# A change to a kernel

A Trainium2 kernel in raw Bass. Each change is traced through the code before it is run; then its result is given, and at the end why.

## The inputs

From the reference program:

~~~python
D_MODEL = 1024
BATCH = 1
SEQ = 128
DEPTH = 1
DEC_BATCH = 1
DEC_SEQ = 512
PAST_LEN = 128
GRID_W = 64
HG_HEADS = 4
HG_DK = 128
HG_DV = 128
HG_CHUNK = 64
DA_HEADS = 4
DA_DQK = 64
DA_DV = 2 * DA_DQK
Q_BLOCK = 128
N_EXPERTS = 16
EC_CAPACITY = 2
D_FF_EXPERT = 1024
ROPE_BASE = 10000.0
EPS = 1e-6
HG_W = HG_HEADS * HG_DK
HG_WV = HG_HEADS * HG_DV
DA_WQK = DA_HEADS * 2 * DA_DQK
DA_WV = DA_HEADS * DA_DV
SPLIT_SIZES = (HG_W, HG_W, HG_W, HG_WV, HG_WV, DA_WQK, DA_WQK, DA_WV, 2 * D_MODEL)
N_IN = sum(SPLIT_SIZES)
kernel_name = 'hybrid_hgrn2_diffattn_ec_moe_diffusion_step'
_drawn_inputs = setup_inputs
def setup_inputs(seed: int = 0) -> dict:
    key = jax.random.key(seed)
    ks = jax.random.split(key, 26)
    def nrm(k, shape, s):
        return jax.random.normal(k, shape, jnp.float32) * s
    D = D_MODEL
    return {
        'x_prompt': nrm(ks[0], (BATCH, SEQ, D), 1.0),
        'x_sample': nrm(ks[1], (DEC_BATCH, DEC_SEQ, D), 1.0),
        'cache_k': nrm(ks[2], (DEC_BATCH, DEPTH, PAST_LEN, DA_HEADS, 2, DA_DQK), 1.0),
        'cache_v': nrm(ks[3], (DEC_BATCH, DEPTH, PAST_LEN, DA_HEADS, DA_DV), 1.0),
        'state_hgrn': nrm(ks[4], (DEC_BATCH, DEPTH, 2, HG_HEADS, HG_DK, HG_DV), 0.5),
        'c': nrm(ks[5], (DEC_BATCH, D), 1.0),
        'c_ctx': nrm(ks[6], (D,), 1.0),
        'norm1_w': 1.0 + nrm(ks[7], (DEPTH, D), 0.02),
        'norm2_w': 1.0 + nrm(ks[8], (DEPTH, D), 0.02),
        'w_mod': nrm(ks[9], (DEPTH, D, 6 * D), 0.5 * D ** -0.5),
        'b_mod': nrm(ks[10], (DEPTH, 6 * D), 0.02),
        'w_in': nrm(ks[11], (DEPTH, D, N_IN), D ** -0.5),
        'b_gate': nrm(ks[12], (DEPTH, 2 * D), 0.02),
        'hgrn_lb_logits': nrm(ks[13], (2, DEPTH + 1, HG_W), 0.1),
        'hgrn_norm_w': 1.0 + nrm(ks[14], (DEPTH, HG_HEADS, HG_DV), 0.02),
        'qk_norm_w': 1.0 + nrm(ks[15], (DEPTH, 2, DA_DQK), 0.02),
        'diff_lambda': nrm(ks[16], (DEPTH, 4, DA_DQK), 0.1),
        'diff_subln_w': 1.0 + nrm(ks[17], (DEPTH, DA_DV), 0.02),
        'w_branch_hgrn': nrm(ks[18], (DEPTH, HG_WV, D), HG_WV ** -0.5),
        'w_branch_attn': nrm(ks[19], (DEPTH, DA_WV, D), DA_WV ** -0.5),
        'w_out': nrm(ks[20], (DEPTH, D, D), D ** -0.5),
        'router_w': nrm(ks[21], (DEPTH, D, N_EXPERTS), D ** -0.5),
        'w_exp_gate': nrm(ks[22], (DEPTH, N_EXPERTS, D, D_FF_EXPERT), D ** -0.5),
        'w_exp_up': nrm(ks[23], (DEPTH, N_EXPERTS, D, D_FF_EXPERT), D ** -0.5),
        'w_exp_down': nrm(ks[24], (DEPTH, N_EXPERTS, D_FF_EXPERT, D), D_FF_EXPERT ** -0.5),
    }
def setup_inputs(seed=0):
    import zlib
    import numpy as np
    out = dict(_drawn_inputs(seed))
    spreads = {}
    factors = {'cache_k': 3.467,
     'cache_v': 2.863,
     'state_hgrn': 8.0,
     'norm1_w': 3.01,
     'norm2_w': 8.0,
     'b_gate': 8.0,
     'hgrn_norm_w': 8.0,
     'qk_norm_w': 2.776,
     'diff_lambda': 7.664,
     'diff_subln_w': 25.076}
    for name, (base, spread) in spreads.items():
        noise = np.random.default_rng([zlib.crc32(name.encode()), seed]).standard_normal(out[name].shape)
        drawn = base * np.exp(spread * noise) if base else spread * noise
        out[name] = jnp.asarray(drawn.astype(out[name].dtype))
    for name, factor in factors.items():
        out[name] = (out[name] * factor).astype(out[name].dtype)
    return out
~~~

## The kernel

This version passes the check below. Parts that the changes do not touch are left out, as marked.

~~~python
from contextlib import ExitStack
import concourse.bass as bass
from concourse import mybir
# ... lines 4 to 9 stand in the diff
AX_X = mybir.AxisListType.X
P = 128
D = 1024
KD = D // P
NCTX, NLAT, NPAST = 128, 512, 128
T = NCTX + NLAT
NT = T // P
H = 4
# ... lines 18 to 21 left out
EPS = 1e-6
SCALE = DQK ** -0.5
LAM_INIT = 0.2
# ... lines 25 to 37 stand in the diff
        def sem(name):
            return ctx.enter_context(nc.semaphore(name))
        N_ARENA = 30680
        arena = ctx.enter_context(nc.sbuf_tensor("arena", [P, N_ARENA], F32))[:, :]
        top = [0]
        def take(n):
            a = arena[:, top[0]:top[0] + n]
            top[0] += n
            assert top[0] <= N_ARENA, (top[0], N_ARENA)
            return a
        NRAW = 3
# ... lines 49 to 55 left out
        oh = sg_flat.rearrange("p (h t) -> p h t", h=H)
        oa = take(2560).rearrange("p (h t) -> p h t", h=H)
        mg = arena[:, o_vso + 2560:o_vso + 7680].rearrange("p (c t) -> p c t", c=8)
        const = take(K_N)
        o_st = top[0] - 512
# ... lines 61 to 67 stand in the diff
        sel = const[:, K_SEL:K_SEL + 384].rearrange("p (w n) -> p w n", w=3)
        at = [0]
        def col(n):
# ... lines 71 to 75 left out
        bgate = col(16)
# ... lines 77 to 81 left out
        subln8 = take(1)
# ... lines 83 to 94 left out
        mx = take(2)
        nm, zz = [take(2) for _ in range(2)], [take(2) for _ in range(2)]
        rz = [take(2) for _ in range(3)]
        mix = take(1)
        sso, rso = take(1), take(1)
# ... lines 100 to 105 stand in the diff
        xt = [part(0, 1024), part(1024, 1024)]
        sq1 = part(2048, 1024)
        hf = part(3072, 1024).rearrange("p (k t) -> p k t", k=KD)
        qT = part(0, 2560).rearrange("p (h t) -> p h t", h=H)
        kT = part(2560, 2560).rearrange("p (h t) -> p h t", h=H)
# ... lines 111 to 115 left out
        onb = part(11776, 128)
# ... lines 117 to 131 left out
        SC = part(9600, 768).rearrange("p (d j e) -> p d j e", d=2, j=3)
# ... lines 133 to 135 left out
        gate = part(0, 10240).rearrange("p (c t) -> p c t", c=16)
# ... lines 137 to 171 left out
        Wh = [ctx.enter_context(nc.sbuf_tensor(f"w_hi{s}", [P, 2048], F32R))[:, :] for s in range(NHL)]
        Wl = [ctx.enter_context(nc.sbuf_tensor(f"w_lo{s}", [P, 2048], F32R))[:, :] for s in range(NHL)]
        act_hi = ctx.enter_context(nc.sbuf_tensor("act_hi", [P, KD, T], F32R))[:, :, :]
        act_lo = ctx.enter_context(nc.sbuf_tensor("act_lo", [P, KD, T], F32R))[:, :, :]
# ... lines 176 to 181 left out
        def pair(n):
            return PS[:, 1024 * n:1024 * n + 1024]
        def bank(b):
            return PS[:, 512 * b:512 * b + 512]
        xpsum = pair(3).rearrange("p (k t) -> p k t", k=KD)[:, :, 0:CAP]
        def as2(a):
            return a.rearrange("p (b t) -> p b t", b=2)[:, :, 0:320]
        def halves(a):
            return a.rearrange("p (b t) -> p b t", b=2)
        full = [sem(f"psum_full{n}") for n in range(4)]
        free = [sem(f"psum_free{n}") for n in range(4)]
        ledger = [0] * 4
        USE = {}
        def use(key, pr, units=2, beside=0):
            assert key not in USE
            USE[key] = (pr, ledger[pr] - beside, ledger[pr] + units, units)
            ledger[pr] += units
        PIECES, RAWNO, SPLITNO, RELEASE = [], {}, {}, {}
        def piece(key, srcs, split=True):
            RAWNO[key] = len(PIECES)
            if split:
                SPLITNO[key] = len(SPLITNO)
            PIECES.append((key, srcs, split))
        def rows(w, c0, n, k0, k):
            return w[k0 * P:(k0 + k) * P, c0:c0 + n].rearrange("(k p) n -> p k n", p=P)
        def mod_pieces(j):
            for s in range(2):
                piece(("mod", j, s), [(0, 512, 4, rows(w_mod, 512 * j, 512, 4 * s, 4))], split=False)
        ITER = [(h, i) for h in range(H) for i in range(NT)]
        NI = len(ITER)
        STEPS = []
        for j in range(4):
            mod_pieces(j)
            STEPS.append(("mod", j))
# ... lines 216 to 261 stand in the diff
                if h + 1 < H and lv in (3, 5):
                    STEPS.append(("f", h + 1, lv // 2 - 1))
                if h + 1 < H and lv in (4, 6):
# ... lines 265 to 294 stand in the diff
        for j in LATE[2:]:
            mod_pieces(j)
            STEPS.append(("mod", j))
        STEPS.append(("top",))
        def modpair(j):
            return 3 if 6 <= j < 10 else 2
        for st in STEPS:
# ... lines 302 to 337 left out
            elif k in ("o", "oT"):
                use(st, 3)
            elif k == "states":
                h = st[1]
                use(("kT", h, 0), 3)
                use(("kT", h, 1), 3)
# ... lines 344 to 350 stand in the diff
                use(("my", c), 2 * (c % 2) + 1)
            elif k == "h2T":
                if st[1] < NT:
                    use(("h2T", st[1]), 3 if st[1] % 2 == 0 else 1)
# ... lines 355 to 359 left out
        def filled(eng, key):
            eng.wait_ge(full[USE[key][0]], USE[key][2])
        def release(ins, key):
            return ins.then_inc(free[USE[key][0]], USE[key][3])
        def begin(pe, key):
            if USE[key][1]:
                pe.wait_ge(free[USE[key][0]], USE[key][1])
        def wrote(ins, key):
            return ins.then_inc(full[USE[key][0]], USE[key][3])
        s_small = sem("s_small")
        s_late = sem("s_late")
        s_raw = [sem(f"s_raw{s}") for s in range(NRAW)]
        s_hi, s_lo = sem("s_hi"), sem("s_lo")
        s_wused = sem("s_wused")
        s_rused = sem("s_rused")
        s_x = [sem("s_xin0"), sem("s_xin1")]
        s_sq1, s_r1, s_xn, s_hf, s_hh, s_hl = (sem(n) for n in ("s_sq1", "s_r1", "s_xn", "s_hf", "s_hh", "s_hl"))
        s_cond, s_mrow, s_lbe, s_lame = sem("s_cond"), sem("s_mrow"), sem("s_lbe"), sem("s_lame")
        s_neg = sem("s_neg")
        s_pool = sem("s_pool")
        s_v = sem("s_v")
        s_sqq, s_rdq, s_rq, s_qr = sem("s_sqq"), sem("s_rdq"), sem("s_rq"), sem("s_qr")
        s_nm, s_p, s_A, s_AT = sem("s_nm"), sem("s_p"), sem("s_A"), sem("s_AT")
        s_sqo, s_ro = sem("s_sqo"), sem("s_ro")
        s_pv, s_onb, s_oaT, s_oa = sem("s_pv"), sem("s_onb"), sem("s_oaT"), sem("s_oa")
        s_sig, s_f, s_ln, s_sub, s_e, s_qk, s_attn = (sem(n) for n in ("s_sig", "s_f", "s_ln", "s_sub", "s_e", "s_qk", "s_attn"))
        s_qsilu, s_ksum = sem("s_qsilu"), sem("s_ksum")
        s_eb, s_ebl, s_ksb, s_qb, s_S, s_so = (sem(n) for n in ("s_eb", "s_ebl", "s_ksb", "s_qb", "s_S", "s_so"))
        s_sq5, s_rd5, s_r5, s_og, s_tl = sem("s_sq5"), sem("s_rd5"), sem("s_r5"), sem("s_og"), sem("s_tl")
        s_oth, s_otl, s_mgh, s_mgl, s_mg = (sem(n) for n in ("s_oth", "s_otl", "s_mgh", "s_mgl", "s_mg"))
        s_x1in, s_x1, s_sq2, s_r2, s_xn2, s_h2, s_rm, s_re, s_aff = (
            sem(n) for n in ("s_x1in", "s_x1", "s_sq2", "s_r2", "s_xn2", "s_h2", "s_rm", "s_re", "s_aff"))
        s_xrow = [sem("s_xrow0"), sem("s_xrow1")]
        s_gi, s_gt, s_kc = sem("s_gi"), sem("s_gt"), sem("s_kc")
# ... lines 394 to 399 stand in the diff
        s_icp, s_gath, s_xgT, s_xgf, s_xgh, s_xgl = (sem(n) for n in ("s_icp", "s_gath", "s_xgT", "s_xgf", "s_xgh", "s_xgl"))
        s_gt_e, s_up, s_dn, s_silu, s_a, s_aT, s_afc, s_ahi, s_alo, s_y, s_scat, s_gcp = (sem(n) for n in (
            "s_gt_e", "s_up", "s_dn", "s_silu", "s_a", "s_aT", "s_afc", "s_ahi", "s_alo", "s_y", "s_scat", "s_gcp"))
        rawfill = {}
        count = [0] * NRAW
        for n, (key, srcs, split) in enumerate(PIECES):
# ... lines 406 to 408 left out
        for key, srcs, split in PIECES:
            if not split:
                modno[key] = len(modno) + 1
        used, nw, nr = {}, 0, 0
        for key, _, _ in PIECES:
# ... lines 414 to 420 left out
            elif k in ("tok", "out"):
                if key[2] == 0:
                    nw += 1
                    used[key] = (s_wused, nw)
                else:
                    used[key] = (full[2], USE[(k, key[1], 4)][2])
            elif k == "f":
                used[key] = (full[1], USE[("f", key[1], 1)][2])
# ... lines 429 to 435 stand in the diff
        def landed(eng, key):
            eng.wait_ge(s_raw[RAWNO[key] % NRAW], rawfill[key])
        def rawv(key):
            return raw[RAWNO[key] % NRAW]
        def hl(key):
# ... lines 441 to 472 stand in the diff
        @block.sync
        def _(sp):
            small = [
                (const, A["const"]),
                (cols, A["cols"]),
# ... lines 478 to 481 left out
            for dst, src in small[0:2]:
                sp.dma_start(dst, src).then_inc(s_small, 16)
            def load(n):
                key, srcs, split = PIECES[n]
                if n >= NRAW:
                    old = PIECES[n - NRAW][0]
                    if old in SPLITNO:
                        sp.wait_ge(s_lo, SPLITNO[old] + 1)
                    else:
                        sp.wait_ge(*used[old])
                for off, cols, k, src in srcs:
                    dst = raw[n % NRAW][:, off:off + cols * k].rearrange("p (k n) -> p k n", k=k)
                    sp.dma_start(dst, src).then_inc(s_raw[n % NRAW], 16)
# ... lines 495 to 498 left out
            def load_brow(j):
                sp.dma_start((brow11 if j == 11 else brow)[0:1, :], A["b_mod"][0:1, 512 * j:512 * j + 512]).then_inc(s_brow11 if j == 11 else s_brow, 16)
# ... lines 501 to 505 left out
            for dst, src in small[2:]:
                sp.dma_start(dst, src).then_inc(s_late, 16)
# ... lines 508 to 512 left out
            for n in range(8, len(PIECES) - 1):
                if n == out_at["nk"]:
                    sp.wait_ge(s_qr, 2 * NT)
                    sp.dma_start(new_k[0, 0].rearrange("t h m d -> t (h m d)"), kctx).then_inc(s_nk, 16)
                    for d in range(2):
                        sp.dma_start(state0[:, d], A["state_hgrn"][0, 0, d].rearrange("h k e -> k h e")).then_inc(s_st0, 16)
# ... lines 519 to 528 stand in the diff
                        sp.dma_start(x1[:, i, :], x_tile[i]).then_inc(s_x1in, 16)
                    sp.dma_start(router, A["router_w"][0].rearrange("(k p) e -> p k e", p=P)).then_inc(s_x1in, 16)
            filled(sp, ("g1", 5, 1))
            load_brow(10)
            load_brow(11)
# ... lines 534 to 541 left out
            def epiece(w, e, k, slot):
                src = w[bass.ds(e, 1), bass.ts(k, 2 * P), :].rearrange("a (k p) n -> p (a k) n", p=P)
                sp.dma_start(eraw[slot].rearrange("p (k n) -> p k n", k=2), src).then_inc(s_er[slot], 16)
# ... lines 545 to 547 left out
            for n in range(8):
                if n == NRE - NRAW:
                    sp.wait_ge(s_lo, len(SPLITS))
                    sp.wait_ge(*used[("mod", LATE[-1], 1)])
# ... lines 552 to 574 left out
        def _(pool):
# ... lines 576 to 637 left out
        def _(act):
# ... lines 639 to 649 left out
            def hi(key):
                n, w = SPLITNO[key], width(key)
                landed(act, key)
                if n >= NHL:
                    act.wait_ge(*used[SPLITS[n - NHL]])
                a.activation(hl(key)[0][:, 0:w], rawv(key)[:, 0:w], ACT.Copy).then_inc(s_hi, 1)
            def evac(dst, key, func=ACT.Copy, src=None, **kw):
                filled(act, key)
                release(a.activation(dst, src, func, **kw), key)
            def da_exp(n):
                h, i = ITER[n]
                nk = 640 if i else 128
                act.wait_ge(s_nm, n + 1)
                for m in range(2):
                    filled(act, ("s", n, m))
# ... lines 665 to 674 stand in the diff
                        for c in range(2):
                            evac(G1[:, c, 512 * (j - 4):512 * (j - 3)], ("g1", j, c), src=bank(4))
                    if j in (10, 11):
                        act.wait_ge(s_mgl, 8)
                        evac(G2s[0:CAP, 512 * (j - 10):512 * (j - 9)], ("g2", j), src=bank(4)[0:CAP, :])
                elif k == "xT":
                    i = st[1]
                    act.wait_ge(s_hf, i + 1)
                    a.activation(act_hi[:, :, P * i:P * i + P], hf, ACT.Copy).then_inc(s_hh, 1)
                    if i + 2 < NT:
                        square_x(i + 2)
                elif k == "tok" and st[2] == 1:
                    g = st[1]
                    for i in range(NT):
                        key = ("tok", g, i)
                        if g < 2:
# ... lines 691 to 693 left out
                            a.activation(sqq, bank(i), ACT.Square).then_inc(s_sqq, 1)
# ... lines 695 to 702 left out
                elif k == "qkT":
                    act.wait_ge(s_hl, NT)
# ... lines 705 to 707 left out
                elif k == "da":
# ... lines 709 to 717 left out
                    if 0 <= n - 1 < NI:
# ... lines 719 to 721 left out
                        a.activation(sqo, bank(6)[:, 0:P], ACT.Square, scale=rz[(n - 1) % 3][:, 0:1], accum_out=sso).then_inc(s_sqo, 1)
                    if 0 <= n < NI:
                        nk = 640 if ITER[n][1] else 128
                        if n:
                            act.wait_ge(s_pv, n)
# ... lines 727 to 734 stand in the diff
                        act.wait_ge(s_scan, h)
                        filled(act, ("diag", h - 1))
                    evac(halves(Fb[:, d, :]), st, ACT.Sigmoid, src=as2(pair(d)))
# ... lines 738 to 744 left out
                elif k == "lev":
                    h, lv = st[1], st[2]
                    act.wait_ge(s_sub, LEVELS * h + lv + 1)
                    a.activation(E[lv % 2], E[lv % 2], ACT.Exp).then_inc(s_e, 1)
                elif k == "prep":
                    h = st[1]
                    act.wait_ge(s_qk, LEVELS * (h + 1))
# ... lines 752 to 760 left out
                elif k == "sq":
                    h = st[1]
                    filled(act, ("o", h))
                    a.activation(sq5, pair(3)[:, 0:T], ACT.Square).then_inc(s_sq5, 1)
# ... lines 765 to 781 stand in the diff
                        act.wait_ge(s_mg, 8)
                        for c in range(8):
                            a.activation(act_hi[:, c, :], mg[:, c, :], ACT.Copy).then_inc(s_mgh, 1)
# ... lines 785 to 795 left out
            def xhi(e):
                act.wait_ge(s_xgf, e + 1)
                a.activation(xh, xgt3, ACT.Copy).then_inc(s_xgh, 1)
            def ahi(e):
                act.wait_ge(s_aT, e + 1)
                a.activation(ah, xpsum, ACT.Copy).then_inc(s_ahi, 1)
# ... lines 802 to 814 left out
            def ehi_at(e, j):
                act.wait_ge(s_er[(j + 2) % NRE], (e * 2 + (j - 4) // 6 + 1) * 16)
                act.wait_ge(s_eu, e * 12 + (j - 6))
                a.activation(Wh[(j + 2) % NHL], eraw[(j + 2) % NRE], ACT.Copy).then_inc(s_eh, 1)
# ... lines 819 to 838 left out
        def _(dve):
# ... lines 840 to 851 left out
            def lo(key):
                n, w = SPLITNO[key], width(key)
                dve.wait_ge(s_hi, n + 1)
                h_, l_ = hl(key)
                v.tensor_tensor(l_[:, 0:w], rawv(key)[:, 0:w], h_[:, 0:w].bitcast(F32), ALU.subtract).then_inc(s_lo, 1)
# ... lines 857 to 870 left out
            def norm_q(g, i):
# ... lines 872 to 878 left out
                release(v.tensor_tensor(q3, bank(i).rearrange("p (g e) -> p g e", g=8), r, ALU.mult), ("tok", g, i))
                read(("tok", g, i))
                dve.wait_ge(free[i // 2], USE[("tok", g, i)][2])
# ... lines 882 to 902 left out
            def da_comb(n):
                nk = 640 if ITER[n][1] else 128
                dve.wait_ge(free[1], USE[("s", n, 1)][2])
                dve.wait_ge(free[0], USE[("s", n, 0)][2])
# ... lines 907 to 910 left out
                v.scalar_tensor_tensor(out=p0, in0=p1, scalar=mix, in1=p0, op0=ALU.mult, op1=ALU.add).then_inc(s_A, 1)
                own(s_A)
# ... lines 913 to 919 stand in the diff
                return a.rearrange("p (g b) -> p g b", b=128 >> lv)
            def part_of(a, lv, second):
                half = 64 >> lv
                b = blocks(a, lv)
                return b[:, :, half:2 * half] if second else b[:, :, 0:half]
            def sub(h, lv):
                half = 64 >> lv
# ... lines 927 to 934 left out
                v.tensor_tensor(part_of(e[:, 1, :], lv, 1), rb, b[:, :, half:2 * half], ALU.subtract).then_inc(s_sub, 1)
                own(s_sub)
            def place(h, lv):
                nb, half = 1 << lv, 64 >> lv
                for d in range(2):
                    filled(dve, ("lev", h, lv, d))
                    out = attn.rearrange("p (c g b) -> p c g b", c=NT, g=nb)
# ... lines 942 to 948 stand in the diff
            link(v.tensor_tensor(lbt[:, :, 0, :], lbl[:, :, 0, :], lbs, ALU.subtract))
            v.tensor_tensor(lbt[:, :, 1, :], lbl[:, :, 1, :], lbs, ALU.subtract).then_inc(s_lbt, 1)
# ... lines 951 to 954 left out
            v4 = lamv.rearrange("p (a b) e -> p a b e", b=2)
            link(v.tensor_tensor(lamp, v4[:, :, 0, :], v4[:, :, 1, :], ALU.mult))
# ... lines 957 to 966 stand in the diff
                    release(v.tensor_tensor(modc[:, 4 * j:4 * j + 4, :], src, bcol[:, 4 * j:4 * j + 4].unsqueeze(2).broadcast_to([P, 4, 2]),
                                            ALU.add), ("modcol", j))
                    read(("modcol", j))
                    if j in (3, 9):
                        dve.wait_ge(free[modpair(j)], USE[("modcol", j)][2])
                        a_, n_, q0 = (A1, n1c, 8) if j == 3 else (A2, n2c, 32)
                        link(v.scalar_tensor_tensor(out=a_, in0=modc[:, q0:q0 + 8, :], scalar=1.0,
                                                    in1=n_.unsqueeze(2).broadcast_to([P, 8, 2]), op0=ALU.add, op1=ALU.mult))
                elif k == "xT":
# ... lines 976 to 978 left out
                    if i:
                        dve.wait_ge(s_hh, i)
                        dve.wait_ge(s_hl, i)
# ... lines 982 to 984 left out
                    dve.wait_ge(free[3], USE[("xT", i)][2])
# ... lines 986 to 990 left out
                    v.tensor_tensor(act_lo[:, :, P * i:P * i + P], hf, act_hi[:, :, P * i:P * i + P].bitcast(F32),
                                    ALU.subtract).then_inc(s_hl, 1)
# ... lines 993 to 1000 left out
                elif k == "da":
                    n_ = st[1]
                    if n_ == -1:
                        v.tensor_scalar(subln8, subln, 1.0 - LAM_INIT, None, ALU.mult).then_inc(s_tbl, 1)
# ... lines 1005 to 1049 left out
                elif k == "lev":
# ... lines 1051 to 1058 left out
                    half = 64 >> lv
# ... lines 1060 to 1090 left out
                elif k == "states":
# ... lines 1092 to 1094 left out
                    for d in range(2):
                        filled(dve, ("U", h, d))
                        U = bank(4 + d).rearrange("p (s e) -> p s e", s=4)
                        v.tensor_copy(SO[:, d, :], U[:, 0, :]).then_inc(s_so, 1)
                        own(s_so)
                        for j in range(3):
                            c = 1 + j if d == 0 else 4 - j
                            at = P * c + (P - 1 if d == 0 else 0)
                            old = state0[:, d, h, :] if j == 0 else SC[:, d, j - 1, :]
# ... lines 1104 to 1109 left out
                elif k == "sq":
# ... lines 1111 to 1119 left out
                    dve.wait_ge(free[3], USE[("o", h)][2])
                    v.tensor_tensor(g3, g3, sg[:, h], ALU.mult).then_inc(s_og, 1)
                    own(s_og)
                elif k == "mrg":
                    c = st[1]
                    if c == 0:
                        for q in range(8):
                            dve.wait_ge(s_oth, q + 1)
                            v.tensor_tensor(act_lo[:, q, :], (oh, oa)[q // 4][:, q % 4, :], act_hi[:, q, :].bitcast(F32),
                                            ALU.subtract).then_inc(s_otl, 1)
                            own(s_otl)
# ... lines 1131 to 1136 stand in the diff
                    filled(dve, ("my", c))
                    release(v.tensor_tensor(halves(mt[1]), as2(pair(USE[("my", c)][0])), halves(gate[:, 8 + c, :]), ALU.mult), ("my", c))
                    read(("my", c))
                    for b in ("mx", "my"):
                        dve.wait_ge(free[USE[(b, c)][0]], USE[(b, c)][2])
# ... lines 1142 to 1149 left out
                elif k == "out" and st[2] == 1:
                    nh = st[1]
                    if nh == 0:
                        dve.wait_ge(s_x1in, 16 * (NT + 1))
                        dve.wait_ge(free[2], USE[("g1", 5, 1)][2])
                    for i in range(NT):
# ... lines 1156 to 1159 left out
                        dve.wait_ge(free[i // 2], USE[("out", nh, i)][2])
# ... lines 1161 to 1163 left out
                elif k == "h2T":
# ... lines 1165 to 1169 left out
                    if i < NT:
# ... lines 1171 to 1174 left out
                        h2_, pr = h2[i % 2], USE[("h2T", i)][0]
# ... lines 1176 to 1275 left out
        def _(pe):
            t = nc.tensor
            def mm3(out, s, m, start, stop):
                (sh, sl), (mh, ml) = s, m
                t.matmul(out, sh, mh, start=start, stop=False)
                t.matmul(out, sh, ml, start=False, stop=False)
                return t.matmul(out, sl, mh, start=False, stop=stop)
# ... lines 1283 to 1285 left out
            def rows_group(kind, g, s):
                key = (kind, g, s)
                pe.wait_ge(s_lo, SPLITNO[key] + 1)
                wh, wl = both(key, 4)
                for i in range(NT):
                    if s == 0:
                        begin(pe, (kind, g, i))
                    for kk in range(4):
# ... lines 1294 to 1296 left out
                        tok = slice(P * i, P * i + P)
# ... lines 1298 to 1302 left out
            def columns(pr, wh, wl, a0, nk):
                for b in range(2):
                    ins = column_half(pr, b, wh, wl, a0, nk)
                return ins
            def column_half(pr, b, wh, wl, a0, nk):
                tok = slice(320 * b, 320 * b + 320)
# ... lines 1309 to 1325 left out
            for n, st in enumerate(STEPS):
                k = st[0]
                if k == "mod":
# ... lines 1329 to 1346 left out
                    else:
# ... lines 1348 to 1351 left out
                        for w_ in ((0, 1) if j < 6 else (2,)):
# ... lines 1353 to 1355 left out
                            bias = brow11 if j == 11 else brow
# ... lines 1357 to 1364 left out
                elif k == "split":
                    pe.wait_ge(s_hl, NT)
# ... lines 1367 to 1376 left out
                elif k == "da":
                    n_ = st[1]
                    if n_ == -1:
                        pe.wait_ge(free[3], USE[("qkT", 1, NT - 1)][2])
# ... lines 1381 to 1383 left out
                    if 0 <= n_ - 1 < NI:
                        h, i = ITER[n_ - 1]
                        nt = NT if i else 1
                        if n_ >= 2:
                            pe.wait_ge(s_onb, n_ - 1)
                        pe.wait_ge(free[2], USE[("AT", n_ - 1)][2])
                        for j in range(nt):
                            hs = slice(P * h, P * h + P)
# ... lines 1392 to 1409 stand in the diff
                    wh, wl = (w[:, 1024 * d:1024 * d + 1024].rearrange("p (k n) -> p k n", k=8) for w in hl(("f", h)))
                    if b == 0:
                        begin(pe, ("f", h, d))
                    ins = column_half(d, b, wh, wl, 0, 8)
                    if b == 1:
                        wrote(ins, ("f", h, d))
                elif k == "pq":
                    _, h, b = st
                    pe.wait_ge(s_lo, SPLITNO[("q", h)] + 1)
                    wh, wl = both(("q", h), 8)
# ... lines 1420 to 1424 left out
                elif k == "diag":
# ... lines 1426 to 1428 left out
                    for c in range(NT):
                        tok = slice(P * c, P * c + P)
                        ins = t.matmul(pair(1)[:, tok], Fb[:, 0, tok], qh[:, tok], start=True, stop=True)
                    wrote(ins, st)
                elif k == "lev":
                    h, lv = st[1], st[2]
                    pe.wait_ge(s_qk, LEVELS * h + lv + 1)
# ... lines 1436 to 1442 left out
                elif k == "states":
# ... lines 1444 to 1451 left out
                    for d in range(2):
                        begin(pe, ("U", h, d))
                        pe.wait_ge(free[3], USE[("kT", h, d)][2])
# ... lines 1455 to 1457 left out
                elif k == "o":
# ... lines 1459 to 1462 left out
                    pe.wait_ge(free[2], USE[("U", h, 1)][2])
                    for c in range(NT):
                        tok = slice(P * c, P * c + P)
# ... lines 1466 to 1472 left out
                elif k == "oT":
                    h = st[1]
                    pe.wait_ge(s_og, h + 1)
                    begin(pe, ("oT", h))
                    for c in range(NT):
# ... lines 1478 to 1489 stand in the diff
                        if c == 0:
                            pe.wait_ge(s_otl, 4 * b + 4)
                        key = ("br", b, c // 4)
                        pe.wait_ge(s_lo, SPLITNO[key] + 1)
                        wh, wl = (w[:, :, P * (c % 4):P * (c % 4) + P] for w in both(key, 4))
# ... lines 1495 to 1531 left out
            def piece_mm(pr, ready, sl, hi_, lo_, j):
                pe.wait_ge(s_el, ready)
                wh, wl = (w[sl].rearrange("p (k n) -> p k n", k=2) for w in (Wh, Wl))
# ... lines 1535 to 1585 left out
def tables():
# ... lines 1587 to 1591 left out
    for lv in range(LEVELS):
        half = 64 >> lv
        for j in range(64):
            same = s // (2 * half) == j // half
# ... lines 1596 to 1602 stand in the diff
    ang = np.stack([(tok // 64).astype(np.float32)[:, None] * f, (tok % 64).astype(np.float32)[:, None] * f], 1)
    co, si = np.cos(ang), np.sin(ang)
    co = np.stack([co, co], 2).reshape(4, P, 64)
    si = np.stack([-si, si], 2).reshape(4, P, 64)
# ... lines 1607 to 1622 left out
def kernel(**inputs):
# ... lines 1624 to 1628 left out
    arrays, A = {}, {}
    for name in _INS:
        a = _np.ascontiguousarray(inputs[name])
        arrays[f"in_{name}_dram"] = a
        A[name] = nc.dram_tensor(f"in_{name}_dram", a.shape, _mybir.dt.from_np(a.dtype), kind="ExternalInput").ap()
# ... lines 1634 to 1636 left out
    for name, a in laid.items():
        arrays[name + "_dram"] = a
        A[name] = nc.dram_tensor(name + "_dram", a.shape, F32, kind="ExternalInput").ap()
    outs = []
    for i, (shape, dtype) in enumerate(_OUTS):
        dt = _mybir.dt.from_np(_np.dtype(dtype))
        outs.append(nc.dram_tensor(f"out_{i}_dram", shape, dt, kind="ExternalOutput").ap())
# ... lines 1644 to 1646 left out
~~~

## The check

Each version is built for the chip and then run in the instruction-level simulator with its race detector on. The run must end, and the outputs must be finite and agree with the reference within bounds. A version can fail by a data race, a semaphore race, a deadlock, NaN or inf, wrong values, a read of memory that it has not written, or a refusal by the build. The simulator fills memory that was never written with NaN and refuses most reads of bytes that still belong to an earlier tile.

## Change 1, to the kernel above

~~~diff
--- before.py
+++ after.py
@@ -4,6 +4,7 @@
 F32 = mybir.dt.float32
 F32R = mybir.dt.float32r
 U32 = mybir.dt.uint32
+U8 = mybir.dt.uint8
 I32 = mybir.dt.int32
 ALU = mybir.AluOpType
 ACT = mybir.ActivationFunctionType
@@ -25,13 +26,14 @@
 LEVELS = 7
 C_HQ, C_FF, C_FB, C_HI, C_HG, C_DQ, C_DK, C_DV, C_GL = (512 * i for i in range(9))
 TOK = [C_DQ, C_DK, C_DV, C_HI, C_HG]
-K_ID, K_MASK, K_RESET, K_SEL, K_COS, K_SIN = 0, 128, 128 + 14 * 64, 1664, 2048, 2304
+K_ID, K_MASK, K_RESET, K_SEL, K_COS, K_SIN = 0, 128, 352, 992, 1376, 1632
 K_N = K_SIN + 256
 K_COLS = 245
 def fused_step(nc, A, outs):
     y_prompt, y_sample, new_k, new_v, new_state = outs
     xn_rows = nc.dram_tensor("xn_rows", (T, D), F32, kind="Internal").ap()
     y_rows = nc.dram_tensor("y_rows", (T, D), F32, kind="Internal").ap()
+    gl_raw = nc.dram_tensor("gl_raw", (16, P, T), F32, kind="Internal").ap()
     w_in, w_mod = A["w_in"][0], A["w_mod"][0]
     x_tile = [A["x_prompt"][0]] + [A["x_sample"][0, i * P:(i + 1) * P, :] for i in range(4)]
     with ExitStack() as ctx:
@@ -61,7 +63,7 @@
         take(512)
         cols = take(K_COLS)
         ident = const[:, K_ID:K_ID + 128]
-        masks = const[:, K_MASK:K_MASK + 14 * 64].rearrange("p (d l j) -> p d l j", d=2, l=LEVELS)
+        masks = const[:, K_MASK:K_MASK + 224].bitcast(U8).rearrange("p (d l j) -> p d l j", d=2, l=LEVELS)
         reset = const[:, K_RESET:K_RESET + T]
         cosT = const[:, K_COS:K_COS + 256].rearrange("p (i e) -> p i e", i=4)
         sinT = const[:, K_SIN:K_SIN + 256].rearrange("p (i e) -> p i e", i=4)
@@ -100,6 +102,7 @@
         ss5, rs5 = take(5), take(5)
         rmx, rzz, rrz = take(5), take(5), take(5)
         mrow = take(512)
+        gst = [take(320) for _ in range(2)]
         state0 = arena[:, o_st:o_st + 1024].rearrange("p (d h e) -> p d h e", d=2, h=H)
         def part(base, n):
             return X[:, base:base + n]
@@ -216,46 +219,83 @@
         for i in range(NT):
             STEPS.append(("xT", i))
         STEPS.append(("split",))
+        def gl_piece(c):
+            piece(("gl", c), [(0, 256, 8, rows(w_in, C_GL + 256 * c, 256, 0, 8))])
+        def head_pieces(h):
+            piece(("f", h), [(0, 128, 8, rows(w_in, C_FF + 128 * h, 128, 0, 8)), (1024, 128, 8, rows(w_in, C_FB + 128 * h, 128, 0, 8))])
+            piece(("q", h), [(0, 128, 8, rows(w_in, C_HQ + 128 * h, 128, 0, 8))])
+        def br_piece(b, n):
+            w = A[("w_branch_hgrn", "w_branch_attn")[b]][0]
+            piece(("br", b, n), [(0, 512, 4, rows(w, 512 * n, 512, 0, 4))])
+        def out_piece(n, s):
+            piece(("out", n, s), [(0, 512, 4, rows(A["w_out"][0], 512 * n, 512, 4 * s, 4))])
+        def split(*key):
+            STEPS.append(("sp", key))
         for g in range(5):
             for s in range(2):
                 piece(("tok", g, s), [(0, 512, 4, rows(w_in, TOK[g], 512, 4 * s, 4))])
-                STEPS.append(("tok", g, s))
-                if s == 0 and g in (1, 2):
-                    STEPS.append(("qkT", g - 1))
+        for c in range(5):
+            gl_piece(c)
+        head_pieces(0)
+        head_pieces(1)
+        gl_piece(5)
+        head_pieces(2)
+        mod_pieces(6)
+        gl_piece(6)
+        head_pieces(3)
+        mod_pieces(7)
+        gl_piece(7)
+        br_piece(0, 0)
+        br_piece(1, 0)
+        mod_pieces(8)
+        br_piece(0, 1)
+        mod_pieces(9)
+        mod_pieces(4)
+        br_piece(1, 1)
+        mod_pieces(5)
+        for n in range(2):
+            for s in range(2):
+                out_piece(n, s)
+        order = [k for k, _, sp in PIECES if sp]
+        for key in order[0:2]:
+            split(*key)
+        for n in range(10):
+            g, s = n // 2, n % 2
+            split(*order[n + 2])
+            STEPS.append(("tok", g, s))
+            if s == 0 and g in (1, 2):
+                STEPS.append(("qkT", g - 1))
+        def half(k, pr):
+            STEPS.append(("gl", k // 2, k % 2, pr))
+        def drain(k):
+            STEPS.append(("glv", k // 2, k % 2))
+        at_da = {2: ("gl", 2), 6: ("gl", 3), 10: ("gl", 4), 14: ("f", 0), 18: ("q", 0)}
         STEPS.append(("da", -1))
         for n in range(NI + 2):
             STEPS.append(("da", n))
-        def head_pieces(h):
-            piece(("f", h), [(0, 128, 8, rows(w_in, C_FF + 128 * h, 128, 0, 8)), (1024, 128, 8, rows(w_in, C_FB + 128 * h, 128, 0, 8))])
-            piece(("q", h), [(0, 128, 8, rows(w_in, C_HQ + 128 * h, 128, 0, 8))])
-        def gl_piece(c):
-            piece(("gl", c), [(0, 256, 8, rows(w_in, C_GL + 256 * c, 256, 0, 8))])
-        head_pieces(0)
-        head_pieces(1)
-        mod_pieces(6)
-        head_pieces(2)
-        mod_pieces(7)
-        head_pieces(3)
-        mod_pieces(8)
-        gl_piece(0)
-        gl_piece(1)
-        mod_pieces(9)
-        gl_piece(2)
-        gl_piece(3)
-        mod_pieces(4)
-        gl_piece(4)
-        gl_piece(5)
-        mod_pieces(5)
-        gl_piece(6)
-        gl_piece(7)
+            if 1 <= n - 1 <= 20:
+                drain(n - 2)
+            if n in at_da:
+                split(*at_da[n])
+            if 1 <= n <= 20:
+                half(n - 1, 3)
         def projections(h):
             return [("pf", h, 0, 0), ("pf", h, 0, 1), ("pf", h, 1, 0), ("pf", h, 1, 1), ("pq", h, 0), ("pq", h, 1)]
-        STEPS += projections(0)[0:2] + [("f", 0, 0)] + projections(0)[2:4] + [("f", 0, 1)] + projections(0)[4:6]
+        split("f", 1)
+        STEPS += projections(0)[0:2] + [("f", 0, 0)] + projections(0)[2:4] + [("f", 0, 1)]
+        split("q", 1)
+        STEPS += projections(0)[4:6]
         STEPS += [("fa", 0, 0), ("fa", 0, 1), ("q", 0)]
+        split("gl", 5)
         STEPS += [("pre", 0), ("diag", 0)]
+        LEVEL_SPLITS = {(0, 4): ("f", 2), (0, 6): ("q", 2), (1, 0): ("gl", 6), (1, 4): ("f", 3), (1, 6): ("q", 3), (2, 0): ("gl", 7),
+                        (2, 4): ("br", 0, 0), (2, 6): ("br", 1, 0), (3, 0): ("br", 0, 1)}
         for h in range(H):
             todo = projections(h + 1) if h + 1 < H else []
+            k0 = 20 + 4 * h
             for lv in range(LEVELS):
+                if (h, lv) in LEVEL_SPLITS:
+                    split(*LEVEL_SPLITS[h, lv])
                 STEPS.append(("lev", h, lv))
                 if todo:
                     STEPS.append(todo.pop(0))
@@ -265,30 +305,44 @@
                     STEPS.append(("fa", h + 1, lv // 2 - 2))
                 if lv == 0:
                     if h:
-                        STEPS += [("sq", h - 1), ("oT", h - 1)]
+                        STEPS.append(("sq", h - 1))
+                        drain(k0 - 1)
+                        STEPS.append(("oT", h - 1))
                     STEPS.append(("dattn", h))
+            if h + 1 < H:
+                half(k0, 1)
             STEPS.append(("prep", h))
             if h + 1 < H:
+                drain(k0)
                 STEPS.append(("q", h + 1))
-            STEPS += [("mod", 6 + h), ("states", h), ("o", h)]
+            STEPS.append(("mod", 6 + h))
+            if h + 1 < H:
+                half(k0 + 1, 1)
+                drain(k0 + 1)
+            STEPS.append(("states", h))
+            if h + 1 < H:
+                half(k0 + 2, 1)
+                drain(k0 + 2)
+            STEPS.append(("o", h))
             if h + 1 < H:
                 STEPS += [("pre", h + 1), ("diag", h + 1)]
+                half(k0 + 3, 0)
             else:
-                STEPS += [("sq", h), ("oT", h)]
+                STEPS += [("mod", 4), ("sq", h), ("oT", h)]
         LATE = [4, 5, 10, 11]
         for c in range(8):
-            STEPS.append(("gl", 2 * c))
-            STEPS.append(("gl", 2 * c + 1))
-            if c in (1, 3):
-                STEPS.append(("mod", LATE[c // 2]))
-        for c in range(8):
-            if c % 4 == 0:
-                for b, w in enumerate((A["w_branch_hgrn"][0], A["w_branch_attn"][0])):
-                    piece(("br", b, c // 4), [(0, 512, 4, rows(w, 512 * (c // 4), 512, 0, 4))])
             STEPS.append(("mrg", c))
+            if c == 3:
+                split("br", 1, 1)
+                split("out", 0, 0)
+                STEPS.append(("mod", 5))
         for n in range(2):
             for s in range(2):
-                piece(("out", n, s), [(0, 512, 4, rows(A["w_out"][0], 512 * n, 512, 4 * s, 4))])
+                if (n, s) == (0, 0):
+                    split("out", 0, 1)
+                    split("out", 1, 0)
+                if (n, s) == (0, 1):
+                    split("out", 1, 1)
                 STEPS.append(("out", n, s))
         for i in range(NT + 1):
             STEPS.append(("h2T", i))
@@ -344,7 +398,11 @@
                 use(("U", h, 0), 2, 1)
                 use(("U", h, 1), 2, 1, 1)
             elif k == "gl":
-                use(st, st[1] % 2)
+                pr = st[3]
+                if pr == 3:
+                    use(("gl", st[1], st[2]), pr)
+                else:
+                    use(("gl", st[1], st[2]), pr, 1, 1)
             elif k == "mrg":
                 c = st[1]
                 use(("mx", c), 2 * (c % 2))
@@ -394,6 +452,8 @@
         s_nk, s_nv, s_st, s_yrow, s_yout = (sem(n) for n in ("s_nk", "s_nv", "s_st", "s_yrow", "s_yout"))
         s_st0, s_go = sem("s_st0"), sem("s_go")
         s_brow, s_brow11, s_lbt, s_scan = sem("s_brow"), sem("s_brow11"), sem("s_lbt"), sem("s_scan")
+        s_gst = [sem("s_gst0"), sem("s_gst1")]
+        s_gin = [sem(f"s_gin{c}") for c in range(8)]
         s_icq, s_xgm, s_rt, s_ebl2, s_tbl = (sem(n) for n in ("s_icq", "s_xgm", "s_rt", "s_ebl2", "s_tbl"))
         s_er = [sem(f"s_er{s}") for s in range(NRE)]
         s_eh, s_el, s_eu = sem("s_eh"), sem("s_el"), sem("s_eu")
@@ -429,7 +489,8 @@
             elif k == "q":
                 used[key] = (full[0], USE[key][2])
             elif k == "gl":
-                used[key] = (full[1], USE[("gl", 2 * key[1] + 1)][2])
+                pr, _, made, _ = USE["gl", 2 * key[1] + 1, 1]
+                used[key] = (full[pr], made)
             elif k == "br":
                 c = 4 * key[2] + 3
                 used[key] = (full[USE[("my", c)][0]], USE[("my", c)][2])
@@ -441,32 +502,16 @@
             s = SPLITNO[key] % NHL
             return Wh[s], Wl[s]
         SPLITS = [k for k, _, sp in PIECES if sp]
-        AHEAD = 2
-        before = {}
-        nxt = 0
-        for n, st in enumerate(STEPS):
-            k = st[0]
-            last = None
-            ahead = AHEAD
-            if k in ("tok", "out"):
-                last = SPLITNO[st]
-            elif k == "pf" and st[2] == 0 and st[3] == 0:
-                last, ahead = SPLITNO[("f", st[1])], 1
-            elif k == "pq" and st[2] == 0:
-                last, ahead = SPLITNO[("q", st[1])], 1 if st[1] < H - 1 else 0
-            elif k == "lev" and st[1] == H - 1 and st[2] in (3, 5):
-                last, ahead = SPLITNO[("gl", st[2] // 2 - 1)], 0
-            elif k == "gl" and st[1] % 2 == 0:
-                last = SPLITNO[("gl", st[1] // 2)]
-            elif k == "mrg" and st[1] % 4 == 0:
-                last = SPLITNO[("br", 1, st[1] // 4)]
-            todo = []
-            if last is not None:
-                while nxt < len(SPLITS) and nxt <= last + (ahead if k != "mrg" else 1):
-                    todo.append(SPLITS[nxt])
-                    nxt += 1
-            before[n] = todo
-        assert nxt == len(SPLITS)
+        assert [st[1] for st in STEPS if st[0] == "sp"] == SPLITS
+        def gl_bank(c, b):
+            pr = USE["gl", c, b][0]
+            return bank(7) if pr == 3 else bank(2 * pr + b)
+        oaT = pair(2)[:, 640:640 + P]
+        def oa_made(eng, n):
+            if n + 2 < NI:
+                filled(eng, ("AT", n + 2))
+            else:
+                eng.wait_ge(s_oaT, n + 3 - NI)
         def width(key):
             return 1024 if key[0] == "q" else 2048
         block = ctx.enter_context(nc.Block())
@@ -519,10 +564,22 @@
                 if n == out_at["nv"]:
                     sp.wait_ge(free[USE[("tok", 2, 0)][0]], USE[("tok", 2, 0)][2])
                     sp.dma_start(new_v[0, 0].rearrange("t h d -> t (h d)"), vd[:, 0, :]).then_inc(s_nv, 16)
-                if n in (RAWNO[("gl", 2)], RAWNO[("gl", 4)]):
-                    filled(sp, ("o", H - 1) if n == RAWNO[("gl", 2)] else ("g1", 4, 1))
-                    load_brow(4 if n == RAWNO[("gl", 2)] else 5)
+                if n == RAWNO[("br", 1, 1)]:
+                    filled(sp, ("o", H - 1))
+                    load_brow(4)
+                    for b in range(2):
+                        sp.wait_ge(s_gst[b], 16 * 16)
+                    for c in range(8):
+                        sp.dma_start(gate[:, c::8, :], gl_raw[c::8].rearrange("j p t -> p j t")).then_inc(s_gin[c], 16)
+                if n == RAWNO[("out", 0, 0)]:
+                    filled(sp, ("g1", 4, 1))
+                    load_brow(5)
                 load(n)
+                old = next((k for k, lag in ((PIECES[n - 3][0], 3), (PIECES[n - 6][0], 6)) if k[0] == "gl" and (k[1] < 5) == (lag == 3)), None)
+                if old:
+                    for k in range(4 * old[1], 4 * old[1] + 4):
+                        sp.wait_ge(free[USE["gl", k // 2, k % 2][0]], USE["gl", k // 2, k % 2][2])
+                        sp.dma_start(gl_raw[k // 2, :, 320 * (k % 2):320 * (k % 2) + 320], gst[k % 2]).then_inc(s_gst[k % 2], 16)
                 if n == RAWNO[("out", 0, 0)]:
                     sp.wait_ge(s_mg, 8)
                     for i in range(NT):
@@ -665,10 +722,10 @@
                     release(a.activation(pm[n % 2][m][:, 0:nk], pair(m)[:, 0:nk], ACT.Exp, scale=SCALE,
                                          bias=nm[n % 2][:, m:m + 1], accum_out=zz[n % 2][:, m:m + 1]), ("s", n, m))
             for n, st in enumerate(STEPS):
-                for key in before[n]:
-                    hi(key)
                 k = st[0]
-                if k == "mod":
+                if k == "sp":
+                    hi(st[1])
+                elif k == "mod":
                     j = st[1]
                     evac(mrow[0:2, :], ("modrow", j), src=bank(2 * modpair(j))[0:2, :])
                     if j in (4, 5):
@@ -727,8 +784,8 @@
                         evac(ATs[:, 0:nk], ("AT", n), src=pair(2)[:, 0:nk])
                     if n >= 2:
                         h, i = ITER[n - 2]
-                        act.wait_ge(s_oaT, n - 1)
-                        a.activation(oa[:, h, P * i:P * i + P], bank(7)[:, 0:P], ACT.Copy, scale=subln8).then_inc(s_oa, 1)
+                        oa_made(act, n - 2)
+                        a.activation(oa[:, h, P * i:P * i + P], oaT, ACT.Copy, scale=subln8).then_inc(s_oa, 1)
                 elif k == "f":
                     h, d = st[1], st[2]
                     if h and d == 0:
@@ -765,17 +822,20 @@
                 elif k == "oT":
                     h = st[1]
                     evac(oh[:, h, :], ("oT", h), src=pair(3)[:, 0:T], scale=hnw[:, h:h + 1])
-                elif k == "gl":
-                    c = st[1]
-                    if c == 0:
-                        act.wait_ge(s_so, 2 * H)
-                    evac(halves(gate[:, c, :]), st, ACT.Sigmoid, src=as2(pair(c % 2)), bias=bgate[:, c:c + 1])
+                elif k == "glv":
+                    _, c, b = st
+                    if c:
+                        act.wait_ge(s_gst[b], 16 * c)
+                    filled(act, ("gl", c, b))
+                    release(a.activation(gst[b], gl_bank(c, b)[:, 0:320], ACT.Identity, bias=bgate[:, c:c + 1]), ("gl", c, b))
                 elif k == "mrg":
                     if st[1] == 0:
-                        filled(act, ("gl", 15))
-                        filled(act, ("gl", 14))
+                        act.wait_ge(s_hl, NT)
+                        filled(act, ("q", H - 1))
                         for c in range(8):
                             a.activation(act_hi[:, c, :], (oh, oa)[c // 4][:, c % 4, :], ACT.Copy).then_inc(s_oth, 1)
+                    act.wait_ge(s_gin[st[1]], 16)
+                    a.activation(gate[:, st[1]::8, :], gate[:, st[1]::8, :], ACT.Sigmoid).then_inc(s_sig, 1)
                     if st[1] == 7:
                         filled(act, ("my", 7))
                         filled(act, ("my", 6))
@@ -913,7 +973,7 @@
             def da_norm(n):
                 dve.wait_ge(s_ro, n + 1)
                 if n:
-                    dve.wait_ge(s_oaT, n)
+                    oa_made(dve, n - 1)
                 v.tensor_scalar(onb, bank(6)[:, 0:P], rso, rz[n % 3][:, 0:1], ALU.mult, ALU.mult).then_inc(s_onb, 1)
                 own(s_onb)
             def blocks(a, lv):
@@ -942,7 +1002,7 @@
                     out = out[:, :, :, half:2 * half] if d == 0 else out[:, :, :, 0:half]
                     msk = masks[:, d, lv, :].rearrange("p (c g j) -> p c g j", c=1, g=nb).broadcast_to([P, NT, nb, half])
                     src = bank(4 + 2 * (lv % 2) + d)[:, 0:320].rearrange("p (c g j) -> p c g j", c=NT, g=nb)
-                    release(v.copy_predicated(out, msk.bitcast(I32), src), ("lev", h, lv, d))
+                    release(v.copy_predicated(out, msk, src), ("lev", h, lv, d))
                     read(("lev", h, lv, d))
             dve.wait_ge(s_small, 32)
             link(v.tensor_tensor(lbs, lbl[:, :, 0, :], lbl[:, :, 1, :], ALU.max))
@@ -957,10 +1017,10 @@
             v.tensor_reduce(lam[:, 0:2], lamp, AX_X, ALU.add).then_inc(s_lame, 1)
             own(s_lame)
             for n, st in enumerate(STEPS):
-                for key in before[n]:
-                    lo(key)
                 k = st[0]
-                if k == "mod" and st[1] not in LATE:
+                if k == "sp":
+                    lo(st[1])
+                elif k == "mod" and st[1] not in LATE:
                     j = st[1]
                     filled(dve, ("modcol", j))
                     src = bank(2 * modpair(j) + 1)[:, 0:8].rearrange("p (q c) -> p q c", c=2)
@@ -1131,6 +1191,7 @@
                         dve.wait_ge(s_st, 16 * H)
                     if c:
                         dve.wait_ge(s_mg, c)
+                    dve.wait_ge(s_sig, c + 1)
                     filled(dve, ("mx", c))
                     release(v.tensor_tensor(halves(mt[0]), as2(pair(USE[("mx", c)][0])), halves(gate[:, c, :]), ALU.mult), ("mx", c))
                     read(("mx", c))
@@ -1392,18 +1453,21 @@
                             vals_ = vd[:, 0, hs] if i == 0 else (vd[:, 1 + j, hs] if j < 4 else cv[:, hs])
                             ins = t.matmul(bank(6)[:, 0:P], ATs[:, P * j:P * j + P], vals_, start=j == 0, stop=j == nt - 1)
                         ins.then_inc(s_pv, 1)
+                    if n_ > 2:
+                        pe.wait_ge(s_oa, n_ - 2)
                     if 0 <= n_ < NI:
                         nt = NT if ITER[n_][1] else 1
                         pe.wait_ge(s_A, n_ + 1)
                         begin(pe, ("AT", n_))
                         for j in range(nt):
                             ins = t.transpose(pair(2)[:, P * j:P * j + P], pm[n_ % 2][0][:, P * j:P * j + P], ident)
-                        wrote(ins, ("AT", n_))
                     if n_ >= 2:
                         pe.wait_ge(s_onb, n_ - 1)
-                        if n_ > 2:
-                            pe.wait_ge(s_oa, n_ - 2)
-                        t.transpose(bank(7)[:, 0:P], onb, ident).then_inc(s_oaT, 1)
+                        ins = t.transpose(oaT, onb, ident)
+                    if 0 <= n_ < NI:
+                        wrote(ins, ("AT", n_))
+                    elif n_ >= NI:
+                        ins.then_inc(s_oaT, 1)
                 elif k == "pf":
                     _, h, d, b = st
                     pe.wait_ge(s_lo, SPLITNO[("f", h)] + 1)
@@ -1478,12 +1542,15 @@
                         ins = t.transpose(pair(3)[:, P * c:P * c + P], og[:, P * c:P * c + P], ident)
                     wrote(ins, ("oT", h))
                 elif k == "gl":
-                    c = st[1]
+                    _, c, b, _ = st
                     key = ("gl", c // 2)
                     pe.wait_ge(s_lo, SPLITNO[key] + 1)
                     wh, wl = (w[:, :, P * (c % 2):P * (c % 2) + P] for w in both(key, 8))
-                    begin(pe, st)
-                    wrote(columns(c % 2, wh, wl, 0, 8), st)
+                    begin(pe, ("gl", c, b))
+                    tok = slice(320 * b, 320 * b + 320)
+                    for kk in range(8):
+                        ins = mm3(gl_bank(c, b)[:, 0:320], (wh[:, kk, :], wl[:, kk, :]), (act_hi[:, kk, tok], act_lo[:, kk, tok]), kk == 0, kk == 7)
+                    wrote(ins, ("gl", c, b))
                 elif k == "mrg":
                     c = st[1]
                     for b in range(2):
@@ -1596,7 +1663,7 @@
             second = (s % (2 * half)) >= half
             m[:, 0, lv, j] = same & ~second
             m[:, 1, lv, j] = same & second
-    c[:, K_MASK:K_MASK + 14 * 64] = m.reshape(P, -1)
+    c[:, K_MASK:K_MASK + 224] = np.ascontiguousarray(m.reshape(P, -1).astype(np.uint8)).view(np.float32)
     c[:, K_RESET:K_RESET + T] = (np.arange(T) % P != 0)
     f = np.float32(10000.0) ** (-np.arange(16, dtype=np.float32) / np.float32(16))
     tok = np.arange(NLAT)
~~~

### Trace

1. Hunks in order.
 - U8 is added. `K_MASK` keeps 128; reset, sel, cos, sin move to 352, 992, 1376, 1632. DRAM `gl_raw` (16, P, T) is new.
 - `masks` is a U8 view of 224 words. Arena gains `gst`, 2 x 320 words.
 - Pieces and STEPS are rewritten: explicit `sp` split steps, 32 gate half-products `gl` and drains `glv`, `mod 4` before `sq 3`, `mod 5` after `mrg 3`.
 - `use` for gl: pair 3 with 2 units, or pair 1/0 with 1 unit beside 1.
 - Semaphores `s_gst[2]`, `s_gin[8]`; `used` for gl; `oaT` at `pair(2)[:, 640:768]`; `oa_made`.
 - SP: gate stores, gate reloads, brow loads moved.
 - ACT: split dispatch, oa read, `glv`, in-place sigmoid with `s_sig`.
 - DVE: `oa_made`, U8 predicate, wait on `s_sig`.
 - PE: AT and oaT share one signal; gl halves. Table: mask bytes.

2. Constants. 128 + 224 = 352, 352 + 640 = 992, 992 + 384 = 1376, 1376 + 256 = 1632, and `K_N` = 1888, formerly 2560. The arena loses 672 words and gains 640, so it ends 32 words lower. `o_st = top[0] - 512` starts at const offset 1376, `K_COS`, so of the constants `state0` still overlays exactly cos and sin. The masks are 14 * 64 = 896 bytes = 224 words, written by `.astype(np.uint8)).view(np.float32)` and read with the same (d, l, j) order. Bytes 0 and 1 form finite float patterns. The predicate goes from a 4-byte to a 1-byte integer; a 1-byte dtype may start anywhere in SBUF (the Trainium skill, SBUF page). The skill does not state the mask dtypes of a predicated copy.

3. Piece numbers, taking the eight first mod pieces as 0..7: tok 8..17, gl0..4 18..22, f0 23, q0 24, f1 25, q1 26, gl5 27, f2 28, q2 29, mod6 30-31, gl6 32, f3 33, q3 34, mod7 35-36, gl7 37, br00 38, br10 39, mod8 40-41, br01 42, mod9 43-44, mod4 45-46, br11 47, mod5 48-49, out 50..53. The STEPS splits follow this order, and an assert compares them.

4. Can SP block in the da phase? Stores for gl0 come after `load(21)`, which needs the gl0 split, made in the tok phase. SP waits for drains k=0..3, made at da 2..5. `load(22)` follows; gl4 splits at da 10. gl1 drains end at da 9, so f0 (23) lands before its split at da 14. gl2 drains end at da 13, so q0 (24) is there for da 18. `load(24)` needs the gl3 split at da 6, `load(25)` the gl4 split. ACT's `act.wait_ge(s_gst[b], 16 * c)` for k=4 needs stores k=0 and 2, both issued. For k=18 (c=9) it needs store k=16, issued after `load(25)`. Closed.

5. Head phase. Store k=20 follows `load(33)`, which needs the first mod6 piece used. Drain 21 (c=10, b=1) needs 160 = stores 1,3..19. Drain 22 (c=11, b=0) needs 176, including store 20; it follows `("mod", 6)` on PE, and f2, q2 splits at (0,4), (0,6) let loads 31, 32 go. Drain 23 is at (1,0); SP then loads q3 (34), split at (1,6). For h=1, store 24 follows `load(38)`, gated by mod7. For h=2, store 28 follows `load(43)`, gated by mod8, and drain 30 comes after mod8. Drain 31 is at (3,0). No cycle.

6. Split slots. The value of `NHL` is left out. Tested for three slots: gl3 at da 6 needs gl0, finished at da 4; f1 needs gl4, da 20; f2 at (0,4) needs f1, whose last pf follows lev 3; q2 needs q1, pq done at lev 5; gl6 at (1,0) needs gl5, whose half 23 precedes it; br11 and out00 after mrg 3 need br00 and br10, used through my 3; out01, out10 need br01, br11, used at my 7; out11 follows out(0,0). All close with three.

7. PSUM ledger of halves. Half 20 uses bank 2 and waits for L-1. The prior pair-1 user f(1,1) releases two units at once, so L-1 is reached only at L. Half 21 uses bank 3 and waits L; half 22 uses bank 2 and waits L+1, which needs drain 20. The next diag waits L+3. Half 23 uses bank 1 in pair 0 after q with its two units. In da, every half is in bank 7 and waits for the previous drain; bank 6 holds PV. Different banks, no collision.

8. `oaT` in bank 5 beside AT's columns 512..639. Can PE write while ACT reads? At step n PE waits `s_oa` >= n-2, all reads through step n-1, before the AT transposes, and `begin` covers the AT evacuation. The signal rides on the last transpose; matmuls complete in program order (the Trainium skill, TensorE page). ACT reads oaT for n-2 after `filled AT n`. At n=NI and NI+1 the counts are 1 and 2 on `s_oaT`. `da_norm(n)` waits AT n+1; formerly its oaT also stood behind AT n+1 on PE, so no new cycle. The final read precedes lev 0 through ACT's order, E and `s_qk`.

9. `gst` and `gl_raw`. Each slot has one store in flight: the next drain waits for the previous full count. Do intermediate counts mix? No, store c on a slot is issued only after drain c, itself after 16*c. SP reads a slot after the drain's `free` value. Before reload SP waits 16*16 on both; 32 stores make 16 each, the last issued at n=43 < 47. Two halves write columns 0:320 and 320:640. All 16 rows are written before the read.

10. Reload and sigmoid. DMA c fills `gate[:, c::8, :]`, rows c and c+8, with its own semaphore; ACT waits 16 and sigmoids in place; DVE waits `s_sig` c+1 before using gate c and 8+c. `s_sig` was declared before. No printed line increments it elsewhere, but ACT lines are left out.

11. Who still uses X[0:10240] at the reload? SC (9600..10368) overlaps and is read by `o`; `filled(sp, ("o", H - 1))` stands in front. The old gate write followed `oT 3` in ACT order, while the reload can run beside `sq 3` and `oT 3`, with sq5 and og. Their places are left out. X has room above SC (10368..11776) for two 640-word buffers, so neither reading is proven. `G1` is likewise written by mod 4 before sq 3, place left out.

12. Merge. act_hi is overwritten after `s_hl`, `filled q 3` and, by ACT order, drain 31, which waited for the last gl product. DVE writes act_lo after `s_oth`. brow 4 loads after o(3), as PE mod 4 does; pieces 45, 46 depend on br01's split and mod9. br11 and out00 split before mod 5; brow 5 loads after g1(4,1). The SP wait for `s_mg` 8 comes after `load(50)`, and mrg 4..7 need nothing later. No cycle.

13. Weighing. Queue, slot, bank and count traces close. The riskiest new access is the gate reload into X, closed for SC by the wait on o(3) and open only for sq5 and og, whose lines are left out; the second is the reuse of `s_sig`. No printed line shows a failure, so a pass is the forecast, with a data race as the main alternative.

Verdict before the run: it passes the check (chance of passing: 69 in 100).

### Result

The version failed with a data race.

~~~text
RaceCondition: Single-core race (core 0)
READ(arena) without proper synchronization with prior op WRITE(arena) which is Activation instruction #288, but this READ is only synchronized with Activation instructions through #287.
Prior Instruction I-1435 : ACT Activation out=[dt.float32@arena_set+23168:[[30680, 128], [1, 640]]] in=[dt.float32@ps_set+3072:[[4096, 128], [1, 640]], 0, dt.float32@arena_set+28867:[[30680, 128], [1, 1]], 0] func=ActivationFunctionType.Copy  update:S[psum_free3]+=2
Current Instruction I-1441 : ACT Activation out=[dt.float32r@act_hi_set+1920:[[5120, 128], [1, 640]]] in=[dt.float32@arena_set+23168:[[30680, 128], [1, 640]], 0, 1, 0] func=ActivationFunctionType.Copy  update:S[s_oth]++1
~~~

## Trying a fix

Prior I-1435, instruction #288, is the `oT` evacuation for head 3: 640 words at arena 23168, scaled, releasing `psum_free3` by 2. Current I-1441 copies those words into `act_hi` at 1920 = 3 * 640, so c = 3 of the first merge step, which reads `oh[:, 3, :]`. Both run on ACT, and no wait stands between them. Before the change sixteen `gl` evacuations followed `oT`. PE reused their banks after waiting for their releases, so `filled(act, ("gl", 15))` also carried the completion of `oT`. The change replaced that wait by `filled(act, ("q", H - 1))`, which is signalled before `oT`. A repair can make ACT wait for its own release of `("oT", H - 1)` before the copies. One wait before the loop suffices; `act_hi` and `act_lo` follow through `s_oth`.

~~~diff
--- before.py
+++ after.py
@@ -833,4 +833,5 @@
                         act.wait_ge(s_hl, NT)
                         filled(act, ("q", H - 1))
+                        act.wait_ge(free[3], USE[("oT", H - 1)][2])
                         for c in range(8):
                             a.activation(act_hi[:, c, :], (oh, oa)[c // 4][:, c % 4, :], ACT.Copy).then_inc(s_oth, 1)
~~~

The ledger value of `("oT", H - 1)` on `free[3]` is reached only when I-1435 has completed. That write stands earlier on ACT, and the next pair-3 user, `my` 1, comes after the copies, so the wait can neither pass early nor deadlock. No space is added. The remaining risk is a second fault later in the merge: the `s_sig` counts, should a left-out line also raise it, or the place of `G1` now that `mod` 5 runs after merge step 3. Chance of passing: 80 in 100.

The patched version passed the check.

The run confirms the missing completion wait; the patched version was not run on a chip. The patch cures the fault. It also holds back copies c = 0 to 2, which do not read head 3; the wait could stand before c = 3 alone. "no wait stands between them" is false: the waits on `s_hl` and on `("q", H - 1)` do, but neither follows the write. The pass shows no fault from `s_sig` or `G1`.

## Why change 1 failed

The deciding rule is the message's: queue order on ACT does not order a read after a write; a wait on a signal that follows the write's completion does. Before the change, PE's `begin` for `gl` 15 on pair 1 waited for ACT's release of `gl` 13, which stands behind the `oT` evacuation.

The Trainium skill (VectorE page) measured stale same-engine reads on VectorE and for a ScalarE accumulator output, but there one intervening VectorE op removed them. Here the copies c = 0 to 2 intervene, so harm on a chip is unclear.

The trace in hindsight. No step asked who orders the ACT read of `oh` after the ACT write of `oh`. Step 12 took up exactly the replaced waits, but tested them only for overwriting `act_hi` ("act_hi is overwritten after `s_hl`, `filled q 3`"). That part holds, since drain 31 had waited for the last product. The source operand was never examined.

Step 11 came close: it noted that the old gate write followed `oT 3` "in ACT order", yet pursued only memory overlap in X. Step 13's "No printed line shows a failure" was therefore false, and the access that it ranked riskiest, the gate reload into X, was not the one that raced.

The printed hunks showed the loss: both old `gl` waits removed and the gate products moved ahead of `oT` 3.

The doubts about the gate reload beside `sq` 3 and about `s_sig` concern lines that the patched version keeps unchanged, and it passes. The piece numbers, store counts and constant offsets recount correctly.

To carry over. When a change moves work away from between a producer and a consumer on one engine and swaps the consumer's waits, check that the new waits still follow the completion of the last write to each source operand, and not only that the destination is free.
